# A change to a kernel

A Trainium2 kernel in raw Bass. Each change is traced through the code before it is run; then its result is given, and at the end why.

## The inputs

From the reference program:

~~~python
D_MODEL = 1024
BATCH = 1
SEQ = 256
DEPTH = 1
DEC_BATCH = 8
DEC_SEQ = 1
PAST_LEN = 2048
PAGE_SIZE = 128
N_HEADS = 16
QK_NOPE = 64
QK_ROPE = 32
QK_DIM = QK_NOPE + QK_ROPE
V_HEAD = 64
Q_LORA = 384
KV_LORA = 256
ROPE_THETA = 10000.0
CONV_CH = 1024
CONV_WIDTH = 31
CONV_BUF = CONV_WIDTH - 1
D_FF = 2816
N_BRANCH = 2
N_MOD = 9
Q_BLOCK = 128
EPS = 1e-6
IN_COLS = Q_LORA + KV_LORA + QK_ROPE + 2 * CONV_CH + N_BRANCH * D_MODEL
kernel_name = 'hybrid_mla_conformer_conv_macaron_step'
~~~

The reference program's inputs, by name, type and shape:

~~~text
x_prompt: float32 [1, 256, 1024]
x_sample: float32 [8, 1, 1024]
c_prompt: float32 [1, 1024]
c_sample: float32 [8, 1024]
cache_kv_latent: float32 [160, 128, 256]
cache_k_rope: float32 [160, 128, 32]
state_conv: float32 [8, 30, 1024]
page_table: int32 [8, 16]
w_ada: float32 [1024, 9216]
b_ada: float32 [9216]
g_norm_ffn1: float32 [1024]
w_ffn1_in: float32 [1024, 5632]
w_ffn1_out: float32 [2816, 1024]
g_norm_mix: float32 [1024]
w_in: float32 [1024, 4768]
g_q_lat: float32 [384]
w_uq: float32 [384, 16, 96]
g_q_head: float32 [96]
g_kv_lat: float32 [256]
w_uk: float32 [256, 16, 64]
w_uv: float32 [256, 16, 64]
g_k_head: float32 [96]
w_attn_out: float32 [16, 64, 1024]
w_dw: float32 [31, 1024]
b_dw: float32 [1024]
g_conv_norm: float32 [1024]
b_conv_norm: float32 [1024]
w_conv_out: float32 [1024, 1024]
w_out: float32 [1024, 1024]
g_norm_ffn2: float32 [1024]
w_ffn2_in: float32 [1024, 5632]
w_ffn2_out: float32 [2816, 1024]
~~~

## The kernel

This version passes the check below. Parts that the changes do not touch are left out, as marked.

~~~python
from contextlib import ExitStack
import numpy as np
import concourse.bass as bass
from concourse import mybir
F32 = mybir.dt.float32
F32R = mybir.dt.float32r
I32 = mybir.dt.int32
ALU = mybir.AluOpType
ACT = mybir.ActivationFunctionType
AX_X = mybir.AxisListType.X
ds = bass.ds
P = 128
D = 1024
KT = D // P
SEQ = 256
NB = 8
T = SEQ + NB
NT = 3
TILES = [(0, 128), (128, 128), (256, NB)]
H = 16
NOPE, ROPE, VH = 64, 32, 64
QK = NOPE + ROPE
QL, KL = 384, 256
LAT = QL + KL + ROPE
LT = (QL + KL) // P
FF = 2816
# ... lines 27 to 37 left out
SLOT = 1024
Q_FFN1_IN, Q_FFN1_OUT, Q_QKV, Q_UQV, Q_GATE, Q_AO, Q_CO, Q_WO, Q_FFN2_IN, Q_FFN2_OUT, Q_END = (
    0, 11, 17, 21, 25, 29, 31, 33, 35, 46, 52)
Q_GLU = (19, 20, 23, 24)
GLU_BANKS = ((4, 6), (4, 6), (0, 2), (2, 6))
LAT_BANK = 0
UQ_BANKS = ((2, 3, 4), (5, 6, 7), (0, 1, 2))
# ... lines 45 to 51 left out
ADA_BANK = [6, 2] * 5 + [6, 7, 6, 7, 6, 7, 3, 7]
# ... lines 53 to 55 left out
SF1, CF1, GF1, SM, CM, GM, SF2, CF2, GF2 = range(NMOD)
V_ADA, V_G1, V_GM, V_G2, V_BDW, V_GCN, V_BCN, V_GQH, V_GKH, V_N = 0, 72, 80, 88, 96, 104, 112, 120, 121, 122
# ... lines 58 to 63 stand in the diff
TAPS_FIRST = (2, 3, 3, 0, 2, 3, 0, 3, 3, 0, 3, 3, 0, 2, 2, 2)
GATE_PAGES = (3, 6, 9, 12)
# ... lines 66 to 87 left out
        self.eng, self.sem, self.n, self.i, self.step = eng, sem, 0, None, 0
    def done(self, ins):
        ins.then_inc(self.sem, 1)
        self.n += 1
    def value(self):
        return self.n if self.i is None else self.i * self.step + self.n
    def wait(self):
        self.eng.wait_ge(self.sem, self.value())
    def loop(self, i, step):
        self.i, self.step, self.at = i, step, self.n
# ... lines 98 to 100 left out
def decoder_layer(nc, x, out):
    ctx = ExitStack()
    with ctx:
        def sem(name):
            return ctx.enter_context(nc.semaphore(name))
        base = [1152]
        def sb(name, shape, dt=F32, at=None):
            size = 4 * int(np.prod(shape[1:]))
            size = (size + 31) // 32 * 32
            if at is None:
                at = base[0]
                base[0] += size
            assert at + size <= 229344, (name, at, size)
            return nc.alloc_sbuf_tensor_at(name, shape, dt, offset=at)
        ring = base[0]
        raw = sb("raw", [P, 4, SLOT])
        wH = sb("wH", [P, 4, SLOT], F32R)
        wL = sb("wL", [P, 4, SLOT], F32R)
# ... lines 119 to 124 left out
        epsc = sb("epsc", [P, 1])
        vecT = sb("vecT", [P, V_N])
        gbc = sb("gbc", [P, B_N])
# ... lines 128 to 137 left out
        ident = const[:, C_ID:C_ID + P]
        sel = const[:, C_SEL:C_SEL + H]
        W = base[0]
        X = W + 25088 + 17088
# ... lines 142 to 148 left out
        wukF = sb("wukF", [P, 2, D], at=X + 41152)
# ... lines 150 to 171 left out
        o = X
        lat = sb("lat", [P, NT, LAT], at=o)
# ... lines 174 to 180 stand in the diff
        krT = sb("krT", [P, 2, P], at=o + 12544)
        nsum = sb("nsum", [P, 2, NPG, H], at=o + 13568)
        krq = sb("krq", [P, NPG, ROPE], at=o + 15616)
        ssr = sb("ssr", [P, 2, NPG], at=o + 17664)
# ... lines 185 to 192 stand in the diff
        o += 32768
# ... lines 194 to 199 stand in the diff
        kTH = sb("kTH", [P, 2, KL], F32R, at=o)
        kTL = sb("kTL", [P, 2, KL], F32R, at=o + 2048)
# ... lines 202 to 216 left out
        kvTn = sb("kvTn", [P, 2, NB], at=o); o += 64
        krTn = sb("krTn", [ROPE, NB], at=o); o += 32
        qnT = sb("qnT", [P, H // 2, NB], at=o); o += 256
        qrT = sb("qrT", [P, H, NB], at=o); o += 512
        olat = sb("olat", [P, 2, H, NB], at=o); o += 1024 + 160
        krope = sb("krope", [P, NT, ROPE], at=o); o += 384
        ss6 = sb("ss6", [P, 6], at=o); o += 32
        ri6 = sb("ri6", [P, 6], at=o); o += 32
# ... lines 225 to 231 stand in the diff
        mx = sb("mx", [P, 2, H], at=o); o += 128
        rl = sb("rl", [P, 2, H], at=o)
# ... lines 234 to 238 left out
        junk = u[:, :, :].rearrange("p a b -> p (a b)")
# ... lines 240 to 242 left out
        SCORES = [(0, 0), (2, 320)]
        PS = ctx.enter_context(nc.psum_tensor("PS", [P, 8, 512], F32))
# ... lines 245 to 258 left out
        w_in = [sem(f"w_in{k}") for k in range(4)]
        w_hi, w_lo, w_used = sem("w_hi"), sem("w_lo"), sem("w_used")
        g_free = sem("g_free")
        sq_sum = sem("sq_sum")
        sq_done, ssq_ps, root_done, un_done, uh_done, u_ready = map(
# ... lines 264 to 269 stand in the diff
            ["lat", "k0", "k1", "k2", "wuk", "kt0", "kt1", "samples", "qabs",
             "qt0", "snew", "qt1", "zst"])}
        BY_ACT = {n: i + 1 for i, n in enumerate(
            ["k0", "k1", "k2", "v", "uq0", "uq1", "uq2", "wuk", "kt0", "kt1", "qabs", "qt0", "qt1"])}
        BY_DVE = {n: i + 1 for i, n in enumerate(["lat"])}
        def filled(eng, n):
            eng.wait_ge(use_ps, FILLED[n])
        def read(eng, n):
            eng.wait_ge(*((use_act, BY_ACT[n]) if n in BY_ACT else (use_dve, BY_DVE[n])))
        latH_done, latL_done, zst_done = sem("latH_done"), sem("latL_done"), sem("zst_done")
        new_sb = sem("new_sb")
        ss6_set, tok_ready, tok_sq, tok_ss, tok_root, tok_done = map(
            sem, ["ss6_set", "tok_ready", "tok_sq", "tok_ss", "tok_root", "tok_done"])
# ... lines 283 to 304 left out
        block = ctx.enter_context(nc.Block())
        def wview(w):
# ... lines 307 to 315 stand in the diff
                             ).then_inc(w_in[k], 16)
            def put(dst, src):
                sp.dma_start(dst, src).then_inc(written, 16)
# ... lines 319 to 360 left out
            def ffn_in(q0, w, first=False):
                v = wview(w)
                def quad(j, first=False, between=()):
                    for k in range(4):
                        col = (k // 2) * FF + 256 * j
# ... lines 366 to 379 left out
            def ffn_out(q0, w, between=()):
                v = wview(w)
                for n in range(24):
                    k0, k1 = OUT_KTS[n % 6]
                    col = 256 * (n // 6)
# ... lines 385 to 388 left out
            def pair_stage(q0, v, col0, pairs):
                with sp.Fori(0, pairs // 2) as i:
                    for n in range(4):
                        col = col0 + 512 * i + 256 * (n // 2)
                        chunk(q0 + i, n, v[:, 4 * (n % 2):4 * (n % 2) + 4, ds(col, 256)], 4, 256)
            ffn_in(Q_FFN1_IN, x["w_ffn1_in"], first=True)
            ffn_out(Q_FFN1_OUT, x["w_ffn1_out"],
                    [(i, c, min(n + c, 23)) for i, n in ((7, 7), (8, 10), (9, 14), (10, 16), (11, 20), (12, 23)) for c in range(4)])
# ... lines 397 to 417 stand in the diff
                if t < 2:
                    put(out["kv_latent_prompt"][0, t0:t0 + n, :], kv)
                    put(out["k_rope_prompt"][0, t0:t0 + n, :], kr)
                else:
# ... lines 422 to 428 stand in the diff
            def gate_quad(i):
                for n in range(4):
                    col = gate_col + 512 * i + 256 * (n // 2)
# ... lines 432 to 434 left out
            sp.wait_ge(w_used, 4 * Q_GATE)
# ... lines 436 to 460 left out
            sp.wait_ge(w_used, 4 * Q_CO)
            ada_load(ADA_ATTN + 1)
            wo = wview(x["w_out"])
            for i in range(2):
                for n in range(4):
                    col = 512 * i + 256 * (n % 2)
# ... lines 467 to 469 left out
            for half in range(2):
                c = slice(512 * half, 512 * half + 512)
                for t, (t0, n) in ((0, TILES[0]), (2, TILES[2])) if half else enumerate(TILES):
                    sp.wait_ge(fin_sb, NT * half + min(t, NT - 1 - half) + 1)
# ... lines 474 to 481 left out
        def _(pool):
            nc.gpsimd.memset(vrow[:, :], 0.0).then_inc(memz, 1)
            nc.gpsimd.memset(ones[:, :], 1.0).then_inc(memz, 1)
            nc.gpsimd.memset(epsc[:, :], EPS).then_inc(memz, 1)
            nc.gpsimd.memset(zbuf[:, :, 0:CW - 1], 0.0).then_inc(memz, 1)
            def early_sum(n):
                for kt in range(1, SUMMED[n] + 1):
                    pool.wait_ge(sq_done, KT * n + kt + 1)
                    nc.gpsimd.tensor_tensor(u[:, 0, :], u[:, 0, :], u[:, kt, :], ALU.add).then_inc(sq_sum, 1)
                    pool.wait_ge(sq_sum, sum(SUMMED[:n]) + kt)
            early_sum(0)
            early_sum(1)
            pool.wait_ge(ada_used, ADA_FFN)
            nc.gpsimd.memset(kvn[:, :], 0.0)
            nc.gpsimd.memset(qbd[:, :, :, :], 0.0).then_inc(memz, 1)
            pool.wait_ge(pv_ps, H)
            nc.gpsimd.memset(S[:, :, NPG, :], NEG).then_inc(memz, 1)
            own = Own(pool, own_pool)
            g = nc.gpsimd
# ... lines 501 to 512 left out
            def conv_sum(f_):
# ... lines 514 to 516 left out
                else:
                    pool.wait_ge(ysum_done, f_)
                    g.tensor_tensor(ysum[:, :], ysum[:, :], u[:, f_, :], ALU.add).then_inc(ysum_done, 1)
            pool.wait_ge(st_sb, 4)
            sample_rows(0)
            for b in range(NB):
# ... lines 523 to 526 left out
                nc.gpsimd.tensor_tensor(krq[:, :, :], kr, kr, ALU.mult).then_inc(kr_sq, 1)
# ... lines 528 to 536 left out
            for kt in range(1, KT):
                pool.wait_ge(ysq_done, kt + 1)
                g.tensor_tensor(mrg[:, 0, :], mrg[:, 0, :], mrg[:, kt, :], ALU.add).then_inc(ysq_sum, 1)
# ... lines 540 to 542 left out
        def _(act):
            own = Own(act, own_act)
            f = nc.scalar.activation
            def ahead(q, k, width=SLOT):
                act.wait_ge(w_used, 4 * q + k + 1)
                hi(q + 1, k, width)
            def hi(q, k, width):
                act.wait_ge(w_in[k], 16 * q + 16)
                f(wH[:, k, 0:width], raw[:, k, 0:width], ACT.Copy).then_inc(w_hi, 1)
            act.wait_ge(memz, 1)
            for name, at in (("g_q_lat", B_GQL), ("g_kv_lat", B_GKL), ("g_q_head", B_GQH), ("g_k_head", B_GKH)):
                z = x[name].rearrange("(r n) -> r n", r=1)
                act.dma_start(grow[0:1, at:at + z.shape[1]], z).then_inc(in_gain, 16)
            for name, r in (("b_ada", V_ADA), ("g_norm_ffn1", V_G1), ("g_norm_mix", V_GM), ("g_norm_ffn2", V_G2),
                            ("b_dw", V_BDW), ("g_conv_norm", V_GCN), ("b_conv_norm", V_BCN)):
                z = x[name].rearrange("(r n) -> r n", n=P)
                act.dma_start(vrow[r:r + z.shape[0], :], z).then_inc(in_vec, 16)
            for name, r in (("g_q_head", V_GQH), ("g_k_head", V_GKH)):
                act.dma_start(vrow[r:r + 1, 0:QK], x[name].rearrange("(r n) -> r n", r=1)).then_inc(in_vec, 16)
# ... lines 562 to 566 left out
            def squares(n, kts=range(KT)):
                for kt in kts:
                    f(u[:, kt, :], h[:, kt, :], ACT.Square).then_inc(sq_done, 1)
            def root(n, bank):
                act.wait_ge(ssq_ps, n + 1)
                f(rs[:, :], PS[:, bank, 0:T], ACT.Sqrt, bias=epsc[:, :], scale=1.0 / D).then_inc(root_done, 1)
            def shifted(n):
                act.wait_ge(un_done, 9 * n + 1)
                f(uH[:, :, SEQ:T], u[:, :, SEQ:T], ACT.Copy).then_inc(uh_done, 1)
                shift = (SF1, SM, SF2)[n]
                for kt in range(KT):
                    act.wait_ge(un_done, 9 * n + kt + 2)
                    f(uH[:, kt, 0:SEQ], u[:, kt, 0:SEQ], ACT.Identity,
                      bias=mod[:, KT * shift + kt, 0:1]).then_inc(uh_done, 1)
# ... lines 581 to 585 left out
            f(wdw[:, :, :].rearrange("p a b -> p (a b)"), PS[:, 7, 200:200 + KT * CW], ACT.Copy).then_inc(vec_sb, 1)
# ... lines 587 to 624 left out
            root(1, 2)
            shifted(1)
# ... lines 627 to 638 stand in the diff
            def gate(j):
                for m in range(2):
                    act.wait_ge(prod_done, FT + 2 * j + m + 1)
                    f(gsg[:, m, :], PS[:, GLU_BANKS[j][1] + m, 0:T], ACT.Sigmoid).then_inc(sg_done, 1)
            def latent_hi():
                filled(act, "lat")
                f(latH[:, 3:5, 0:SEQ], PS[:, LAT_BANK, :].rearrange("p (a n) -> p a n", a=2), ACT.Copy).then_inc(latH_done, 1)
                f(latH[:, 0:2, 0:SEQ], PS[:, LAT_BANK + 1, :].rearrange("p (a n) -> p a n", a=2), ACT.Copy).then_inc(latH_done, 1)
                f(latH[:, 2, 0:SEQ], PS[:, LAT_BANK + 2, 0:SEQ], ACT.Copy)
                f(latH[:, :, SEQ:T], PS[:, LAT_BANK + 2, SEQ:SEQ + LT * NB].rearrange("p (a n) -> p a n", a=LT), ACT.Copy
                  ).then_inc(latH_done, 1)
# ... lines 650 to 676 stand in the diff
                  ACT.Copy, scale=scale).then_inc(use_act, 1)
            ahead(Q_GLU[0], 0)
            ahead(Q_GLU[0], 1)
# ... lines 680 to 683 left out
            act.wait_ge(in_wuk, 16)
            f(wukH, wukF[:, :, :], ACT.Copy).then_inc(wukh_done, 1)
# ... lines 686 to 700 stand in the diff
                i_ = f(vtok[:, :, 512 * n:512 * n + 512], PS[:, V_BANKS[n]:V_BANKS[n] + 2, :], ACT.Copy)
# ... lines 702 to 709 stand in the diff
            ahead(Q_UQV + 1, 1)
            query_rows(1)
            ahead(Q_UQV + 1, 2)
            query_rows(2)
            ahead(Q_UQV + 1, 3)
            filled(act, "wuk")
            f(wukT[:, :, :].rearrange("p a b -> p (a b)"), PS[:, 4:8, :].rearrange("p a b -> p (a b)"),
# ... lines 717 to 723 stand in the diff
            ahead(Q_GLU[2], 1)
            gate(2)
            head_root(NT + 1, P)
# ... lines 727 to 730 left out
            act.wait_ge(w_used, 4 * Q_GLU[3] + 2)
# ... lines 732 to 736 left out
            i_.then_inc(use_act, 1)
            act.wait_ge(use_act, BY_ACT["qabs"])
            f(qaH[:, :, :, :], qabs[:, :, :, :], ACT.Copy).then_inc(qah_done, 1)
# ... lines 740 to 746 left out
            def state_columns(i):
                act.wait_ge(st_ps, i + 1)
                for n in range(2):
                    f(stbuf[:, 4 * n:4 * n + 4, 4 * i:4 * i + 4, :].rearrange("p f b t -> p f (b t)"),
                      PS[:, 6 + n, 0:480].rearrange("p (f c) -> p f c", f=4), ACT.Copy).then_inc(st_sb, 1)
            def turned(hd):
# ... lines 753 to 755 left out
                f(pTs[:, hd % 2, :], PS[:, 2 + hd % 2, 0:384], ACT.Copy).then_inc(pT_sb, 1)
# ... lines 757 to 769 left out
            def page_hi(pg, n):
# ... lines 771 to 774 left out
                f(kTH[:, n % 2, :], PS[:, 0, 0:KL], ACT.Copy).then_inc(kTH_done, 1)
            def page_sq(pg, n, s, b):
# ... lines 777 to 780 left out
                bank, c = SCORES[s]
# ... lines 782 to 787 left out
            def norm_roots(b, s):
                act.wait_ge(norm_sum, b + 1)
                f(nsum[:, s, :, :], nsum[:, s, :, :], ACT.Sqrt, bias=epsc[:, :], scale=1.0 / QK).then_inc(norm_root, 1)
# ... lines 791 to 850 left out
            for kt in range(KT):
                act.wait_ge(yn_done, kt + 1)
                f(u[:, kt, :], u[:, kt, :], ACT.Silu, scale=vecT[:, V_GCN + kt:V_GCN + kt + 1],
                  bias=vecT[:, V_BCN + kt:V_BCN + kt + 1]).then_inc(ysilu_done, 1)
# ... lines 855 to 892 left out
        def _(dve):
# ... lines 894 to 907 left out
            def scales(n):
                part, g = ((CF1, V_G1), (CM, V_GM), (CF2, V_G2))[n]
# ... lines 910 to 943 left out
            def mod_columns(i):
# ... lines 945 to 951 left out
                dve.sem_inc(mod_done, 1)
# ... lines 953 to 993 left out
            def residual(m, b, gate, g):
# ... lines 995 to 1004 left out
                v.tensor_tensor(hs, hs, tmp8[:, :, :], ALU.add).then_inc(g_free, 1)
            def ffn_out(q0, g0, gate, last):
                for n in range(24):
                    if n % 6 == 5:
                        dve.wait_ge(w_used, 4 * q0 + n + 1)
# ... lines 1010 to 1019 left out
            dve.sem_inc(ah_done, 2)
# ... lines 1021 to 1030 left out
            mod_columns(12)
            v.memset(ss6[:, :], 1.0).then_inc(ss6_set, 1)
# ... lines 1033 to 1038 stand in the diff
            def rotate(dst, src, t, n, heads):
                half = ROPE // 2
                cos = const[0:n, C_ROPE + 64 * t:C_ROPE + 64 * t + 32]
                sin = const[0:n, C_ROPE + 64 * t + 32:C_ROPE + 64 * t + 64]
                a, b_ = ropet[0:n, 0, 0:heads, :], ropet[0:n, 1, 0:heads, :]
                def bc(z):
                    return z.unsqueeze(1).to_broadcast([n, heads, z.shape[1]])
                own.done(v.tensor_tensor(a, src, bc(cos), ALU.mult))
                own.done(v.tensor_tensor(b_[:, :, 0:half], src[:, :, half:ROPE], bc(sin[:, 0:half]), ALU.mult))
                own.done(v.tensor_tensor(b_[:, :, half:ROPE], src[:, :, 0:half], bc(sin[:, half:ROPE]), ALU.mult))
                own.wait()
                return v.tensor_tensor(dst, a, b_, ALU.add)
            for i, t in enumerate((2, 0, 1)):
# ... lines 1052 to 1064 stand in the diff
            own.done(v.tensor_copy(kvn[0:NB, :], lat[0:NB, 2, QL:QL + KL]))
            def gated(j):
                dve.wait_ge(w_used, 4 * Q_GLU[j] + 4)
                for m in range(2):
                    dve.wait_ge(sg_done, FT + 2 * j + m + 1)
                    i_ = v.tensor_tensor(zbuf[:, 2 * j + m, CW - 1:CW - 1 + T], gsg[:, m, :],
                                         PS[:, GLU_BANKS[j][0] + m, 0:T], ALU.mult)
                    i_.then_inc(prod_done, 1)
                dve.wait_ge(prod_done, FT + 2 * j + 4)
# ... lines 1074 to 1110 stand in the diff
                filled(dve, "samples")
                own.done(v.tensor_copy(qnT[:, :, :], PS[:, 4, 0:64].rearrange("p (a b) -> p a b", b=NB)))
                own.done(v.tensor_copy(qrT[:, :, :], PS[:, 4, 64:192].rearrange("p (a b) -> p a b", b=NB)))
                own.wait()
                dve.sem_inc(rest_sb, 1)
                dve.wait_ge(memz, 5)
                for j in range(4):
                    a = slice(32 * j, 32 * j + 32)
                    own.done(v.tensor_copy(qbd[a, :, j, :].rearrange("p b h -> p h b"), qrT[a, :, :]))
                own.wait()
                dve.sem_inc(rest_sb, 1)
# ... lines 1122 to 1125 left out
            v.tensor_tensor(latL[:, 3:5, 0:SEQ], PS[:, LAT_BANK, :].rearrange("p (a n) -> p a n", a=2),
                            latH[:, 3:5, 0:SEQ].bitcast(F32), ALU.subtract).then_inc(latL_done, 1)
            dve.wait_ge(latH_done, 2)
            v.tensor_tensor(latL[:, 0:2, 0:SEQ], PS[:, LAT_BANK + 1, :].rearrange("p (a n) -> p a n", a=2),
                            latH[:, 0:2, 0:SEQ].bitcast(F32), ALU.subtract).then_inc(latL_done, 1)
            dve.wait_ge(latH_done, 3)
            v.tensor_tensor(latL[:, 2, 0:SEQ], PS[:, LAT_BANK + 2, 0:SEQ], latH[:, 2, 0:SEQ].bitcast(F32), ALU.subtract
                            ).then_inc(latL_done, 1)
            v.tensor_tensor(latL[:, :, SEQ:T], PS[:, LAT_BANK + 2, SEQ:SEQ + LT * NB].rearrange("p (a n) -> p a n", a=LT),
# ... lines 1135 to 1140 stand in the diff
            dve.sem_inc(use_dve, 1)
# ... lines 1142 to 1148 stand in the diff
            for k in range(4):
                ahead(Q_GLU[1], k, SLOT if k < 2 else 768)
# ... lines 1151 to 1155 left out
            head_norm(0, ktok[0][:, :, :], P).then_inc(tok_done, 1)
# ... lines 1157 to 1159 left out
            head_norm(1, ktok[1][:, :, :], P).then_inc(tok_done, 1)
# ... lines 1161 to 1176 left out
            head_norm(NT + 1, qtok[:, 0, :, :], P).then_inc(tok_done, 1)
            head_sum(NT + 2, P)
            ahead(Q_GLU[2], 2)
            head_norm(NT + 2, qtok[:, 1, :, :], P).then_inc(tok_done, 1)
# ... lines 1181 to 1191 left out
            dve.sem_inc(rest_sb, 1)
# ... lines 1193 to 1195 left out
            def mask_max(hd):
# ... lines 1197 to 1204 left out
                v.tensor_reduce(nm[:, s, 1:2], sS[:, s, 128:384], AX_X, ALU.max, negate=True).then_inc(nmax, 1)
            def heads_out(g):
# ... lines 1207 to 1213 left out
                v.tensor_tensor(otok[:, :, hs, :], PS[:, 4 + g % 2, :].rearrange("p (t h d) -> p t h d", t=2, h=4),
                                rl[:, :, hs].unsqueeze(3).to_broadcast([P, 2, 4, VH]), ALU.mult).then_inc(o_sb, 1)
# ... lines 1216 to 1225 left out
            def page_sum(pg, n, s):
                dve.wait_ge(knsq_done, pg + 3)
                v.tensor_reduce(nsum[:, s, n, :], sqb[:, n % 2, :].rearrange("p (h d) -> p h d", h=H),
                                AX_X, ALU.add).then_inc(knsum_done, 1)
# ... lines 1230 to 1442 left out
        def _(pe):
            mm = nc.tensor.matmul
            tr = nc.tensor.transpose
            def product(dst, a, b, start, stop):
                mm(dst, a[0], b[0], start=start, stop=False)
                mm(dst, a[0], b[1], start=False, stop=False)
                return mm(dst, a[1], b[0], start=False, stop=stop)
# ... lines 1450 to 1472 left out
            for kt in range(KT):
# ... lines 1474 to 1476 left out
                bank = (0, 1, 4, 5)[kt % 4]
# ... lines 1478 to 1487 left out
            def mod_rows(i):
                slot, use = ADA_SLOT[i], ADA_SLOT[:i].count(ADA_SLOT[i]) + 1
                bank = ADA_BANK[i]
                if bank in ADA_BANK[:i]:
                    pe.wait_ge(mod_turned, max(k for k in range(i) if ADA_BANK[k] == bank) + 1)
# ... lines 1493 to 1507 left out
            mm(PS[:, 5, 0:B_N - 512], ones[0:1, :], grow[0:1, 512:B_N], start=True, stop=True).then_inc(gain_ps, 1)
# ... lines 1509 to 1557 left out
            def pairs(q0, g0, mov, lo_, hi_):
                with pe.Fori(lo_, hi_) as j:
                    for m in range(2):
                        pe.wait_ge(g_free, g0 + 2 * j + m + 1)
# ... lines 1562 to 1577 stand in the diff
            def lat_t(dst, t, c0, w):
                n = TILES[t][1]
# ... lines 1580 to 1586 stand in the diff
                for t in range(2):
                    lat_t(PS[:, LAT_BANK, SEQ * i + P * t:SEQ * i + P * t + P], t, QL + P * i, P)
# ... lines 1589 to 1602 left out
            for t, (t0, n) in enumerate(TILES):
                if t == 0:
# ... lines 1605 to 1611 stand in the diff
                                     (wukH[:, kt, 512 * c:512 * c + 512], wukL[:, kt, 512 * c:512 * c + 512]),
                                     kt == 0, kt == 1)
                i_.then_inc(use_ps, 1)
            for n_ in range(2):
                pe.wait_ge(w_lo, 4 * Q_UQV + n_ + 1)
# ... lines 1617 to 1624 left out
                i_.then_inc(w_used, 1)
            for n_ in range(6):
                q, k = Q_UQV + (n_ + 2) // 4, (n_ + 2) % 4
# ... lines 1628 to 1640 stand in the diff
                    at = KL * j + 128 * kt
                    i_ = tr(PS[:, 4 + at // 512, at % 512:at % 512 + 128], wukF[:, kt, 128 * j:128 * j + 128], ident)
# ... lines 1643 to 1647 left out
            for t, before in ((0, "uq2"), (1, "wuk")):
                read(pe, before)
                pe.wait_ge(tok_done, t + 1)
                by_head(4 * t, ktok[t])
            read(pe, "kt0")
            glu(2, 0)
            glu(2, 1)
# ... lines 1655 to 1664 stand in the diff
            glu(3, 1)
            read(pe, "wuk")
# ... lines 1667 to 1694 left out
            def scores(hd):
# ... lines 1696 to 1699 left out
                mm(PS[:, b, 128:384], qT[:, hd, 128:256], kT[:, hd, :], start=True, stop=True).then_inc(sc_ps, 1)
# ... lines 1701 to 1719 left out
            def values(hd):
# ... lines 1721 to 1729 left out
                mm(PS[:, b, c], pTs[:, hd % 2, 256:384], vtok[:, 1, vc], start=False, stop=True).then_inc(pv_ps, 1)
            def denominator(b, s):
                pe.wait_ge(lsum_done, b + 1)
                mm(PS[:, 0, 448:448 + H], ones[:, :], lsum[:, s, :], start=True, stop=True).then_inc(den_ps, 1)
# ... lines 1734 to 1911 left out
~~~

## The check

Each version is built for the chip and then run in the instruction-level simulator with its race detector on. The run must end, and the outputs must be finite and agree with the reference within bounds. A version can fail by a data race, a semaphore race, a deadlock, NaN or inf, wrong values, a read of memory that it has not written, or a refusal by the build. The simulator fills memory that was never written with NaN and refuses most reads of bytes that still belong to an earlier tile.

## Change 1, to the kernel above

~~~diff
--- before.py
+++ after.py
@@ -58,6 +58,8 @@
 B_GQL, B_GKL, B_GQH, B_GKH, B_N = 0, 384, 640, 736, 832
 C_ID, C_MASK, C_ROPE, C_NEW, C_SEL, C_N = 0, 128, 512, 704, 832, 848
 QUAD = 32
+STRIPS = [slice(QUAD * g, QUAD * g + NB) for g in range(4)]
+LATQ = LAT // 4
 SUMMED = (4, 5, 3)
 FIN_BANKS = ((2, 3), (6, 7), (0, 1))
 TAPS = (0, 1, 1, 0, 2, 2, 1, 3, 2, 4, 2, 4, 2, 4, 1, 2)
@@ -174,7 +176,8 @@
         latH = sb("latH", [P, LT, T], F32R, at=o + 8064)
         latL = sb("latL", [P, LT, T], F32R, at=o + 8064 + 5280)
         ropet = sb("ropet", [P, 2, H, ROPE], at=o + 8064)
-        qnrow = sb("qnrow", [NB, H, NOPE], at=o + 12160)
+        qnrow = sb("qnrow", [P, H // 4, NOPE], at=o + 12160)
+        qr4 = sb("qr4", [P, H // 4, 4, ROPE], at=o + 13184)
         otok = sb("otok", [P, 2, H, VH], at=o)
         mrg = sb("mrg", [P, KT, T], at=o + 8448)
         kr2 = sb("kr2", [P, 2, NPG, ROPE], at=o + 8448)
@@ -185,8 +188,10 @@
         o += 18624
         qT = sb("qT", [QK, H, SEQ], at=o)
         kT = sb("kT", [QK, H, SEQ], at=o + 16384)
-        ktok = [sb(f"ktok{t}", [P, H, QK], at=a) for t, a in enumerate([o, o + 6144, o + 16384])]
-        qr4 = sb("qr4", [NB, H, 4, ROPE], at=o)
+        ktok = [sb(f"ktok{t}", [P, H, QK], at=a) for t, a in enumerate([o, o + 6144])]
+        ktokS = sb("ktokS", [P, H // 4, QK], at=o + 16384)
+        lqTn = sb("lqTn", [P, 3, NB], at=o + 16384 + 1568)
+        hssS = sb("hssS", [P, H // 4], at=o + 16384 + 1536)
         kv2 = sb("kv2", [P, 2 * NPG, KL], at=o)
         sig = sb("sig", [P, 2 * KT, T], at=o)
         fin = sb("fin", [P, NT, D], at=W)
@@ -194,6 +199,7 @@
         qtok = sb("qtok", [P, NT, H, QK], at=o)
         sS = sb("sS", [P, 2, 384], at=o + 8192)
         pS = sb("pS", [P, 2, 384], at=o + 11264)
+        qtokS = qtok[:, 2, 0:H // 4, :]
         pTs = sb("pTs", [P, 2, 384], at=o + 14336)
         zst = sb("zst", [CW - 1 + NB, D], at=X + 14208)
         ctmp = sb("ctmp", [P, 2, T], at=o)
@@ -225,7 +231,7 @@
         hss = sb("hss", [P, 6, H], at=o); o += 384
         hrs = sb("hrs", [P, 6, H], at=o); o += 384
         gqk = sb("gqk", [P, 1], at=o); o += 32
-        gqkb = sb("gqkb", [NB, QK], at=o); o += 384
+        gqkb = sb("gqkb", [P, QK], at=o); o += 384
         nm = sb("nm", [P, 2, 2], at=o); o += 32
         o += 64
         ls = sb("ls", [P, 2, H], at=o)
@@ -264,6 +270,8 @@
             sem, ["sq_done", "ssq_ps", "root_done", "un_done", "uh_done", "u_ready"])
         sg_done, prod_done, ah_done = sem("sg_done"), sem("prod_done"), sem("ah_done")
         lat_sq, lat_root, lat_ready = sem("lat_sq"), sem("lat_root"), sem("lat_ready")
+        lat_rows = sem("lat_rows")
+        uq_in = [sem(f"uq_in{k}") for k in range(4)]
         use_ps = sem("use_ps")
         use_act, use_dve = sem("use_act"), sem("use_dve")
         FILLED = {n: i + 1 for i, n in enumerate(
@@ -307,9 +315,11 @@
             return w.rearrange("(k p) n -> p k n", p=P)
         @block.sync
         def _(sp):
-            def chunk(q, k, src, n_k, width, first=False):
+            def chunk(q, k, src, n_k, width, first=False, used=False):
                 if first:
                     sp.wait_ge(ada_used, 1)
+                elif used:
+                    sp.wait_ge(w_used, 4 * q + k - 3)
                 else:
                     sp.wait_ge(w_lo, 4 * q + k - 3)
                 sp.dma_start(raw[:, k, 0:n_k * width].rearrange("p (k n) -> p k n", k=n_k), src
@@ -397,21 +407,29 @@
             win = wview(x["w_in"])
             for i in range(2):
                 for k in range(4):
-                    chunk(Q_QKV + i, k, win[:, 4 * i + k:4 * i + k + 1, 0:LAT], 1, LAT)
+                    chunk(Q_QKV + i, k, win[:, 4 * i + k:4 * i + k + 1, 0:LAT], 1, LAT, used=i > 0)
             sp.wait_ge(w_used, 4 * Q_QKV)
             sp.dma_start(wukF[:, :, :], x["w_uk"].rearrange("(k p) h d -> p k (h d)", p=P)).then_inc(in_wuk, 16)
             def glu_quad(j):
                 for k in range(4):
                     col = LAT + (1 - k // 2) * D + 256 * j
-                    chunk(Q_GLU[j], k, win[:, 4 * (k % 2):4 * (k % 2) + 4, col:col + 256], 4, 256)
-            uq = x["w_uq"].rearrange("(k p) h d -> p k (h d)", p=P)
+                    chunk(Q_GLU[j], k, win[:, 4 * (k % 2):4 * (k % 2) + 4, col:col + 256], 4, 256, used=j in (0, 2))
+            uq = x["w_uq"].rearrange("(k p) (g h) d -> p k g (h d)", p=P, g=4)
+            def query_chunk(n):
+                k = (n + 2) % 4
+                q = Q_UQV + (n + 2) // 4
+                sp.wait_ge(w_used, 4 * q + k - 3)
+                for m in range(2):
+                    sp.dma_start(raw[:, k, 0:768].rearrange("p (k g c) -> p k g c", k=3, g=2)[:, :, m, :],
+                                 uq[:, :, 2 * (n % 2) + m, P * (n // 2):P * (n // 2) + P]
+                                 ).then_inc(w_in[k] if m else uq_in[k], 16)
             uv = x["w_uv"].rearrange("(k p) h d -> p k (h d)", p=P)
             glu_quad(0)
             glu_quad(1)
             for n in range(2):
                 chunk(Q_UQV, n, uv[:, :, 512 * n:512 * n + 512], 2, 512)
             for n in range(2):
-                chunk(Q_UQV, 2 + n, uq[:, :, 256 * n:256 * n + 256], 3, 256)
+                query_chunk(n)
             sp.wait_ge(lat_ready, NT)
             for t, (t0, n) in enumerate(TILES):
                 kv, kr = lat[0:n, t, QL:QL + KL], krope[0:n, t, :]
@@ -422,7 +440,7 @@
                     put(out["kv_latent_sample"].rearrange("b o n -> (b o) n"), kv)
                     put(out["k_rope_sample"].rearrange("b o n -> (b o) n"), kr)
             for n in range(2, 6):
-                chunk(Q_UQV + 1, n - 2, uq[:, :, 256 * n:256 * n + 256], 3, 256)
+                query_chunk(n)
             glu_quad(2)
             glu_quad(3)
             gate_col = LAT + 2 * D
@@ -627,12 +645,15 @@
             for q, k in [(Q_QKV + i // 4, i % 4) for i in range(8)]:
                 ahead(q, k, LAT if q == Q_QKV else SLOT)
             act.wait_ge(ss6_set, 1)
-            for t in (2, 0, 1):
+            for t in (0, 1, 2):
                 n = TILES[t][1]
                 own.wait()
-                f(junk[0:n, 0:QL], PS[0:n, 2 * t, 0:QL], ACT.Square, scale=QL ** -0.5,
-                  accum_out=ss6[0:n, 2 * t:2 * t + 1])
-                own.done(f(junk[0:n, 512:512 + KL], PS[0:n, 2 * t + 1, 0:KL], ACT.Square, scale=KL ** -0.5,
+                zq, zk = PS[0:n, 2 * t, 0:QL], PS[0:n, 2 * t + 1, 0:KL]
+                if t == 2:
+                    act.wait_ge(lat_rows, 4)
+                    zq, zk = lat[0:n, t, 0:QL], lat[0:n, t, QL:QL + KL]
+                f(junk[0:n, 0:QL], zq, ACT.Square, scale=QL ** -0.5, accum_out=ss6[0:n, 2 * t:2 * t + 1])
+                own.done(f(junk[0:n, 512:512 + KL], zk, ACT.Square, scale=KL ** -0.5,
                            accum_out=ss6[0:n, 2 * t + 1:2 * t + 2]))
             own.wait()
             f(ss6[:, :], ss6[:, :], ACT.Sqrt, bias=epsc[:, :]).then_inc(lat_root, 1)
@@ -650,27 +671,36 @@
             def key_rows(t):
                 n = TILES[t][1]
                 filled(act, f"k{t}")
+                if t == 2:
+                    f(ktokS[:, :, 0:NOPE], PS[:, 4, 0:256].rearrange("p (h d) -> p h d", d=NOPE), ACT.Copy
+                      ).then_inc(use_act, 1)
+                    return
                 f(ktok[t][0:n, :, 0:NOPE], PS[0:n, 2 * t:2 * t + 2, :].rearrange("p a (h d) -> p (a h) d", d=NOPE),
                   ACT.Copy).then_inc(use_act, 1)
             def query_rows(p):
                 act.wait_ge(w_used, 4 * Q_UQV + 2 * p + 4)
-                for t in range(NT):
-                    m = TILES[t][1]
-                    i_ = f(qtok[0:m, t, :, :].rearrange("p h d -> p (h d)")[:, 512 * p:512 * p + 512],
-                           PS[0:m, UQ_BANKS[p][t], :], ACT.Copy)
-                i_.then_inc(use_act, 1)
+                for t in range(2):
+                    f(qtok[:, t, :, :].rearrange("p (g h) d -> p g (h d)", g=4)[:, :, P * p:P * p + P],
+                      PS[:, UQ_BANKS[p][t], :].rearrange("p (g c) -> p g c", g=4), ACT.Copy)
+                f(qtokS.rearrange("p h d -> p (h d)")[:, P * p:P * p + P], PS[:, UQ_BANKS[p][2], 0:P], ACT.Copy
+                  ).then_inc(use_act, 1)
             def head_sq(i, tok, n):
                 act.wait_ge(tok_sq, i + 1)
-                f(junk[0:n, 0:H * QK], tok, ACT.Square).then_inc(tok_ss, 1)
+                f(junk[:, 0:n * QK], tok.rearrange("p h d -> p (h d)"), ACT.Square).then_inc(tok_ss, 1)
             def head_root(i, n):
+                z = hss[0:n, i, 0:H // 4 if i == NT else H]
                 act.wait_ge(tok_root, 2 * i + 1)
-                f(hss[0:n, i, :], hss[0:n, i, :], ACT.Sqrt, bias=epsc[0:n, :], scale=1.0 / QK).then_inc(tok_root, 1)
+                f(z, z, ACT.Sqrt, bias=epsc[0:n, :], scale=1.0 / QK).then_inc(tok_root, 1)
             def key_sq(t):
-                head_sq(t, ktok[t][0:TILES[t][1], :, :], TILES[t][1])
+                if t == 2:
+                    head_sq(t, ktokS[:, :, :], H // 4)
+                else:
+                    head_sq(t, ktok[t][:, :, :], H)
             def query_sq(i):
-                t = (2, 0, 1)[i]
-                n = TILES[t][1]
-                head_sq(NT + i, qtok[0:n, t, :, :].rearrange("p h d -> p (h d)"), n)
+                if i == 0:
+                    head_sq(NT, qtokS, H // 4)
+                else:
+                    head_sq(NT + i, qtok[:, i - 1, :, :], H)
             def by_head(name, dst, t, b, scale=1.0):
                 filled(act, name)
                 f(dst[:, :, 128 * t:128 * t + 128], PS[0:QK, b:b + 4, :].rearrange("p a (h n) -> p (a h) n", n=128),
@@ -686,15 +716,19 @@
             ahead(Q_GLU[1], 0)
             ahead(Q_GLU[1], 1)
             gate(1)
+            act.wait_ge(uq_in[2], 16)
             ahead(Q_GLU[1], 2, 768)
+            act.wait_ge(uq_in[3], 16)
             ahead(Q_GLU[1], 3, 768)
             key_rows(0)
             key_sq(0)
             key_rows(1)
             head_root(0, P)
             key_rows(2)
+            act.wait_ge(uq_in[0], 16)
             ahead(Q_UQV, 0, 768)
             key_sq(1)
+            act.wait_ge(uq_in[1], 16)
             ahead(Q_UQV, 1, 768)
             act.wait_ge(w_used, 4 * Q_UQV + 2)
             for n in range(2):
@@ -702,8 +736,10 @@
             i_.then_inc(use_act, 1)
             head_root(1, P)
             key_sq(2)
+            act.wait_ge(uq_in[2], 32)
             ahead(Q_UQV, 2, 768)
             head_root(2, NB)
+            act.wait_ge(uq_in[3], 32)
             ahead(Q_UQV, 3, 768)
             query_rows(0)
             ahead(Q_UQV + 1, 0)
@@ -717,7 +753,7 @@
               ACT.Copy).then_inc(use_act, 1)
             query_sq(0)
             by_head("kt0", kT, 0, 0)
-            head_root(NT, NB)
+            head_root(NT, P)
             query_sq(1)
             by_head("kt1", kT, 1, 4)
             ahead(Q_GLU[2], 0)
@@ -1033,6 +1069,9 @@
             for i in range(8):
                 q, k = Q_QKV + i // 4, i % 4
                 ahead(q, k, LAT if q == Q_QKV else SLOT)
+            dve.wait_ge(w_used, 4 * Q_QKV + 8)
+            for g, a in enumerate(STRIPS):
+                v.tensor_copy(lat[0:NB, 2, LATQ * g:LATQ * g + LATQ], PS[a, 4, 0:LATQ]).then_inc(lat_rows, 1)
             dve.wait_ge(lat_root, 1)
             own.done(v.reciprocal(ri6[:, :], ss6[:, :]))
             own.wait()
@@ -1052,13 +1091,17 @@
                 n = TILES[t][1]
                 if i >= 1:
                     dve.wait_ge(lat_ready, i)
-                v.scalar_tensor_tensor(out=lat[0:n, t, 0:QL], in0=PS[0:n, 2 * t, 0:QL],
+                zq, zk, zr = PS[0:n, 2 * t, 0:QL], PS[0:n, 2 * t + 1, 0:KL], PS[0:n, 2 * t + 1, KL:KL + ROPE]
+                if t == 2:
+                    dve.wait_ge(lat_rows, 4)
+                    zq, zk, zr = lat[0:n, t, 0:QL], lat[0:n, t, QL:QL + KL], lat[0:n, t, QL + KL:LAT]
+                v.scalar_tensor_tensor(out=lat[0:n, t, 0:QL], in0=zq,
                                        scalar=ri6[0:n, 2 * t:2 * t + 1], in1=gbc[0:n, B_GQL:B_GQL + QL],
                                        op0=ALU.mult, op1=ALU.mult)
-                v.scalar_tensor_tensor(out=lat[0:n, t, QL:QL + KL], in0=PS[0:n, 2 * t + 1, 0:KL],
+                v.scalar_tensor_tensor(out=lat[0:n, t, QL:QL + KL], in0=zk,
                                        scalar=ri6[0:n, 2 * t + 1:2 * t + 2], in1=gbc[0:n, B_GKL:B_GKL + KL],
                                        op0=ALU.mult, op1=ALU.mult)
-                rotate(krope[0:n, t:t + 1, :], PS[0:n, 2 * t + 1, KL:KL + ROPE].unsqueeze(1), t, n, 1
+                rotate(krope[0:n, t:t + 1, :], zr.unsqueeze(1), t, n, 1
                        ).then_inc(lat_ready, 1)
             dve.wait_ge(lat_ready, NT)
             dve.wait_ge(memz, 5)
@@ -1074,37 +1117,54 @@
                 dve.sem_inc(g_free, 1)
             def head_sum(i, n):
                 dve.wait_ge(tok_ss, i + 1)
+                if i in (2, NT):
+                    z = hssS[:, :] if i == 2 else hss[:, i, 0:H // 4]
+                    own.done(v.tensor_reduce(z, junk[:, 0:H // 4 * QK].rearrange("p (h d) -> p h d", h=H // 4),
+                                             AX_X, ALU.add))
+                    own.wait()
+                    if i == 2:
+                        for g, a in enumerate(STRIPS):
+                            own.done(v.tensor_copy(hss[0:NB, i, 4 * g:4 * g + 4], hssS[a, :]))
+                        own.wait()
+                    dve.sem_inc(tok_root, 1)
+                    return
                 v.tensor_reduce(hss[0:n, i, :], junk[0:n, 0:H * QK].rearrange("p (h d) -> p h d", h=H),
                                 AX_X, ALU.add).then_inc(tok_root, 1)
             def head_inverse(i, n):
                 dve.wait_ge(tok_root, 2 * i + 2)
-                own.done(v.reciprocal(hrs[0:n, i, :], hss[0:n, i, :]))
+                m = H // 4 if i == NT else H
+                own.done(v.reciprocal(hrs[0:n, i, 0:m], hss[0:n, i, 0:m]))
                 own.wait()
             def head_norm(i, tok3, n):
                 head_inverse(i, n)
-                return v.tensor_tensor(tok3, tok3, hrs[0:n, i, :].unsqueeze(2).to_broadcast([n, H, QK]), ALU.mult)
+                m = H // 4 if i == NT else H
+                return v.tensor_tensor(tok3, tok3, hrs[0:n, i, 0:m].unsqueeze(2).to_broadcast([n, m, QK]), ALU.mult)
             def key_rope(t):
                 n = TILES[t][1]
                 read(dve, f"k{t}")
+                if t == 2:
+                    for a in STRIPS:
+                        own.done(v.tensor_copy(ktokS[a, :, NOPE:QK],
+                                               krope[0:NB, 2, :].unsqueeze(1).to_broadcast([NB, H // 4, ROPE])))
+                    own.wait()
+                    dve.sem_inc(tok_sq, 1)
+                    return
                 own.done(v.tensor_copy(ktok[t][0:n, :, NOPE:QK], krope[0:n, t, :].unsqueeze(1).to_broadcast([n, H, ROPE])))
                 own.wait()
                 dve.sem_inc(tok_sq, 1)
             def query_rope(t):
-                n = TILES[t][1]
-                part = qtok[0:n, t, :, NOPE:QK]
-                own.done(rotate(part, part, t, n, H))
+                part = qtokS[:, :, NOPE:QK] if t == 2 else qtok[:, t, :, NOPE:QK]
+                own.done(rotate(part, part, t, P, H // 4 if t == 2 else H))
                 own.wait()
                 dve.sem_inc(tok_sq, 1)
             def samples_norm():
-                q_ = qtok[0:NB, 2, :, :]
-                own.done(head_norm(NT, q_, NB))
-                own.wait()
-                own.done(v.tensor_tensor(q_, q_, gqkb[:, :].unsqueeze(1).to_broadcast([NB, H, QK]), ALU.mult))
-                own.wait()
-                own.done(v.tensor_copy(qnrow[:, :, :], qtok[0:NB, 2, :, 0:NOPE]))
-                filled(dve, "kt1")
+                own.done(head_norm(NT, qtokS, P))
+                own.wait()
+                own.done(v.tensor_tensor(qtokS, qtokS, gqkb[:, :].unsqueeze(1).to_broadcast([P, H // 4, QK]), ALU.mult))
+                own.wait()
+                own.done(v.tensor_copy(qnrow[:, :, :], qtokS[:, :, 0:NOPE]))
                 for r in range(4):
-                    own.done(v.tensor_copy(qr4[:, :, r, :], qtok[0:NB, 2, :, NOPE:QK]))
+                    own.done(v.tensor_copy(qr4[:, :, r, :], qtokS[:, :, NOPE:QK]))
                 own.wait()
                 dve.sem_inc(tok_done, 1)
             def samples_q():
@@ -1135,6 +1195,8 @@
                             latH[:, :, SEQ:T].bitcast(F32), ALU.subtract).then_inc(latL_done, 1)
             own.done(v.tensor_copy(kvTn[:, :, :], PS[:, LAT_BANK + 2, SEQ + 3 * NB:SEQ + 5 * NB].rearrange(
                 "p (a n) -> p a n", a=2)))
+            own.done(v.tensor_copy(lqTn[:, :, :], PS[:, LAT_BANK + 2, SEQ:SEQ + 3 * NB].rearrange(
+                "p (a n) -> p a n", a=3)))
             own.done(v.tensor_copy(krTn[:, :], PS[0:ROPE, LAT_BANK + 2, SEQ + 5 * NB:SEQ + 6 * NB]))
             dve.wait_ge(latL_done, 4)
             own.wait()
@@ -1142,7 +1204,7 @@
             dve.wait_ge(wukh_done, 1)
             v.tensor_tensor(wukL, wukF[:, :, :], wukH.bitcast(F32), ALU.subtract).then_inc(wukl_done, 1)
             own.done(v.tensor_tensor(gqk[:, :], vecT[:, V_GQH:V_GQH + 1], vecT[:, V_GKH:V_GKH + 1], ALU.mult))
-            own.done(v.tensor_tensor(gqkb[:, :], gbc[0:NB, B_GQH:B_GQH + QK], gbc[0:NB, B_GKH:B_GKH + QK], ALU.mult))
+            own.done(v.tensor_tensor(gqkb[:, :], gbc[:, B_GQH:B_GQH + QK], gbc[:, B_GKH:B_GKH + QK], ALU.mult))
             own.wait()
             own.done(v.tensor_scalar(gqkb[:, :], gqkb[:, :], SCALE, None, ALU.mult))
             v.tensor_scalar(gqk[:, :], gqk[:, :], SCALE, None, ALU.mult).then_inc(rest_sb, 1)
@@ -1562,16 +1624,22 @@
                         pair(q0 + j, [(0, 2 * m), (0, 2 * m + 1)], [(0, 4), (4, 8)], 4 * ((g0 + m) % 2), mov, KT)
             ffn_in(Q_FFN1_IN, G_FFN1_IN, 0)
             ffn_out(Q_FFN1_OUT, G_FFN1_OUT, 1)
+            def strips(dst, a, parts, start, stop):
+                for g in range(4):
+                    i_ = mm(dst[STRIPS[g], :], a, parts[g], start=start, stop=stop)
+                return i_
             for kt in range(KT):
                 q, k = Q_QKV + kt // 4, kt % 4
                 pe.wait_ge(w_lo, 4 * q + k + 1)
                 pe.wait_ge(u_ready, KT + 1 + kt + 2)
-                for t, (t0, n) in enumerate(TILES):
+                for t, (t0, n) in enumerate(TILES[0:2]):
                     a = (uH[:, kt, t0:t0 + n], uL[:, kt, t0:t0 + n])
                     product(PS[0:n, 2 * t, 0:QL], a, (wH[:, k, 0:QL], wL[:, k, 0:QL]), kt == 0, kt == KT - 1)
-                    i_ = product(PS[0:n, 2 * t + 1, 0:LAT - QL], a, (wH[:, k, QL:LAT], wL[:, k, QL:LAT]),
-                                 kt == 0, kt == KT - 1)
-                i_.then_inc(w_used, 1)
+                    product(PS[0:n, 2 * t + 1, 0:LAT - QL], a, (wH[:, k, QL:LAT], wL[:, k, QL:LAT]),
+                            kt == 0, kt == KT - 1)
+                strips(PS[:, 4, 0:LATQ], u[:, kt, SEQ:T],
+                       [raw[:, k, LATQ * g:LATQ * g + LATQ] for g in range(4)], kt == 0, kt == KT - 1
+                       ).then_inc(w_used, 1)
             def glu(j, part):
                 za, zb = GLU_BANKS[j]
                 pair(Q_GLU[j], [(0, 2 * part), (0, 2 * part + 1)], [(0, 4), (4, 8)], zb if part == 0 else za, (uH, uL), KT)
@@ -1580,7 +1648,7 @@
                 return tr(dst, lat[0:n, t, c0:c0 + w], ident[0:n, 0:n])
             pe.wait_ge(mod_turned, ADA_FFN)
             glu(0, 0)
-            pe.wait_ge(lat_ready, 1)
+            pe.wait_ge(lat_rows, 4)
             glu(0, 1)
             pe.wait_ge(lat_ready, NT)
             for i in range(2):
@@ -1605,7 +1673,10 @@
                     read(pe, "lat")
                 if t == 2:
                     pe.wait_ge(g_free, G_GLU + 4)
-                for c in range(2):
+                    for kt in range(2):
+                        i_ = strips(PS[:, 4, 0:256], kvTn[:, kt, :],
+                                    [wukF[:, kt, 256 * g:256 * g + 256] for g in range(4)], kt == 0, kt == 1)
+                for c in range(2 if t < 2 else 0):
                     for kt in range(2):
                         i_ = product(PS[0:n, 2 * t + c, :],
                                      (latH[:, 3 + kt, t0:t0 + n], latL[:, 3 + kt, t0:t0 + n]),
@@ -1628,13 +1699,18 @@
                 if n_ % 2 == 0:
                     read(pe, ("k2", "v", "uq0")[n_ // 2])
                 pe.wait_ge(w_lo, 4 * q + k + 1)
-                for t, (t0, n) in enumerate(TILES):
+                for t, (t0, n) in enumerate(TILES[0:2]):
                     bank, c0 = UQ_BANKS[n_ // 2][t], 256 * (n_ % 2)
                     for kt in range(3):
-                        i_ = product(PS[0:n, bank, c0:c0 + 256], (latH[:, kt, t0:t0 + n], latL[:, kt, t0:t0 + n]),
-                                     (wH[:, k, 256 * kt:256 * kt + 256], wL[:, k, 256 * kt:256 * kt + 256]),
-                                     kt == 0, kt == 2)
-                i_.then_inc(w_used, 1)
+                        product(PS[0:n, bank, c0:c0 + 256], (latH[:, kt, t0:t0 + n], latL[:, kt, t0:t0 + n]),
+                                (wH[:, k, 256 * kt:256 * kt + 256], wL[:, k, 256 * kt:256 * kt + 256]),
+                                kt == 0, kt == 2)
+                for kt in range(3 if n_ % 2 else 0):
+                    i_ = strips(PS[:, UQ_BANKS[n_ // 2][2], 0:P], lqTn[:, kt, :],
+                                [raw[:, k - 1 + m, 256 * kt + P * e:256 * kt + P * e + P]
+                                 for m in range(2) for e in range(2)], kt == 0, kt == 2)
+                if n_ % 2:
+                    i_.then_inc(w_used, 2)
             read(pe, "uq1")
             for j in range(H // 2):
                 for kt in range(2):
@@ -1655,10 +1731,13 @@
             read(pe, "kt1")
             pe.wait_ge(tok_done, 3)
             for j in range(H // 2):
-                tr(PS[:, 4, NB * j:NB * j + NB], qnrow[:, 2 * j:2 * j + 2, :].rearrange("p a d -> p (a d)"), ident[0:NB, 0:NB])
+                a = STRIPS[j // 2]
+                tr(PS[:, 4, NB * j:NB * j + NB],
+                   qnrow[a, 2 * (j % 2):2 * (j % 2) + 2, :].rearrange("p a d -> p (a d)"), ident[a, a])
             for hd in range(H):
+                a = STRIPS[hd // 4]
                 i_ = tr(PS[:, 4, 64 + NB * hd:64 + NB * hd + NB],
-                        qr4[:, hd, :, :].rearrange("p r d -> p (r d)"), ident[0:NB, 0:NB])
+                        qr4[a, hd % 4, :, :].rearrange("p r d -> p (r d)"), ident[a, a])
             i_.then_inc(use_ps, 1)
             glu(3, 0)
             pe.wait_ge(sg_done, FT + 6)
~~~

### Trace

1. Hunks in order.
- Constants: STRIPS = partitions 0:8, 32:40, 64:72, 96:104. LATQ = 168.
- Buffers: qnrow [P,4,64] at X+12160, qr4 [P,4,4,32] at X+13184, ktok cut to two, ktokS, hssS and lqTn placed inside kT, qtokS a view of qtok, gqkb on 128 partitions.
- Semaphores: lat_rows and uq_in[0..3].
- sp: some refills wait on w_used, and query chunks become two DMAs each.
- ACT: squares order 0,1,2; new key_rows, query_rows, head_sq and head_root; uq_in waits.
- DVE: lat copied from strips of bank 4; the t == 2 latent is taken from lat; head functions on 4 heads; filled("kt1") removed; lqTn copied; gqkb widened.
- PE: strips() for latent, key and query samples; lat_rows wait; sample transposes from four row strips.

2. Raw reuse. PE now reads `raw[:, k, LATQ*g...]` in the latent product. Q_QKV = 17. The refill for q=18 waits w_used 4*18+k-3 = 69+k, which is chunk (17,k) used. Glu quad 0 (q=19) waits 73+k, chunk (18,k). Glu quad 1 (q=20) keeps w_lo, and its predecessor in raw is read only by the hi/lo splits. Every slot PE reads raw is guarded.

3. Query counts, Q_UQV = 21. query_chunk(0): k=2, q=21, wait 83. n=1: k=3, wait 84. n=2: k=0, q=22, wait 85. n=4: k=2, wait 87. n=5: k=3, wait 88. PE adds 2 after each odd n_, so w_used goes 86, 88, 90, 92. Can the skipped 87 block? `ahead(Q_UQV, 2, 768)` waits 87, so n_=1 must finish, and that needs w_lo 88. The hi of (21,3) comes from `ahead(Q_GLU[1], 3, 768)`, earlier on ACT, and the DVE twin is in the printed loop over k. `ahead(Q_UQV+1, 0)` waits 89, met at 90. It needs hi of (22,1), issued by `ahead(Q_UQV, 1, 768)` earlier. The pair for 92 needs "uq0" and (22,3), both earlier too. Glu quad 2 waits 89+k. No cycle shows.

4. Two DMAs per query chunk. m=0 increments uq_in[k] and m=1 increments w_in[k], so w_in keeps 16 per chunk. ACT waits uq_in[2] and [3] at 16, [0] and [1] at 16, then [2] and [3] at 32. The second DMA on uq_in[2] starts only after w_used 87, past ACT's first wait. One semaphore never has two query DMAs in flight.

5. Layout. Chunk n carries groups 2*(n%2)+m, columns 128*(n//2). The prompt product puts them at c0 = 256*(n_%2), so a bank is four groups of 128, as query_rows reads it. For samples at n_=3, k=1: raw slots 0,1 give groups 0,1,2,3. Three parts of 128 make 384 = 4 heads of 96. The mapping is right.

6. Latent strips. Output [8,168] at partitions 32g of bank 4, K=128. Each strip is its own quadrant, so the four start flags clear separate zero regions, as the Trainium skill's page "PSUM — Partial Sum Buffer" describes. DVE waits w_used 4*17+8 = 76, then copies four strips to lat[0:8,2]. Glu(0,1) writes banks 4 and 5 only after lat_rows 4. ACT and the in-place normalisation also wait for 4. ACT overwrites junk, an alias of u, after its ahead loop waited w_used 76, so PE's reads of `u[:, kt, SEQ:T]` are over.

7. kvTn (8 columns) against 256 columns of wukF per group goes to bank 4, columns 0:256. key_rows(2) reads all 128 partitions; the rows between strips hold glu(1,1)'s finished output, finite. query_rows likewise reads stale rows of banks 4, 7 and 2.

8. ktokS columns 64:96 are written only at STRIPS, yet head_sq(2) squares all partitions. Were the other rows ever written? The bytes at ktokS belong to the X region, whose earlier buffers are in left-out lines. Only strip rows of hssS are copied onward, so no output takes these values. This stays open.

9. hssS and lqTn sit at +1536 and +1568, past ktokS's 1536 bytes. kt0's write of kT comes after head_root(2), which waits for the hssS copies, and after PE has passed the last lqTn read. The overlap is ordered.

10. rotate for qtokS now reads const rows 0:128 at t=2. Whether rows 32, 64 and 96 hold the sample angles is in left-out construction. That cannot be settled here.

11. filled("kt1") removed. qr4 once lay over ktok0; now it spans X+13184 to X+15232, over latL, whose reads ended with the query products. The old guard's alias is gone.

12. Sample transposes. `a = STRIPS[j // 2]`, source `qnrow[a, ...]`, identity `ident[a, a]`, destination `PS[:, 4, NB*j : NB*j+NB]`. The 8x8 identity block is right, and so is the head order: j=0,1 rows 0; j=2,3 rows 32; j=4,5 rows 64; j=6,7 rows 96. K=8, so the start partition picks row tile 0, 32, 64 or 96, while M=128 makes every output cover all four quadrants of bank 4. j=1 (row tile 0) and j=2 (row tile 32) follow directly on PE with no wait, each writing 8 fp32 columns. The same holds at hd=3→4, 7→8 and 11→12.

13. Does PE's order close this? The page "TensorE: Matmul & The Clock Gate" says tiles in different row groups run concurrently with starts about 4 ns apart. The PSUM page says different row tiles may not access one bank at the same time, that software must synchronise them, and that 4 or more fp32 columns gave the collision error. Before the change all sources started at partition 0, one row tile. Nothing between the transposes is a wait; the only increment is on the last. Disjoint columns do not help, since the conflict goes by bank and quadrant.

14. The column strips of steps 6 and 7 differ: one full set of rows, separate column tiles, separate quadrants. That form is allowed.

15. Weighing. Semaphore counts, layout and aliases hold on printed lines. Open points are the unwritten rows of ktokS and the angle rows of const. The supported fault is the unordered writes to bank 4 from four row tiles, present at each strip change. Whether the race detector models row tiles is uncertain, so a pass stays quite possible. The forecast is a PSUM bank conflict in the sample transposes.

Verdict before the run: it fails with a data race (chance of passing: 46 in 100).

### Result

The version read memory that it had not written, or went out of bounds.

~~~text
RuntimeError: Attempt to read data for sbuf tensor ktokS_118 (id: 75) accessed memory that's potentially conflicting with
  - aL_98 (line 116, 
~~~

## Trying a fix

Step 8 left this fault open. `ktokS_118` is what `head_sq(2)` squares on every partition, and the unwritten rows of columns 64:96 likely still belong to `aL_98`, whose declaration is left out. The message is cut after `line 116`. Those rows need a write before `tok_sq` rises.

~~~diff
--- before.py
+++ after.py
@@ -1144,4 +1144,6 @@
                 read(dve, f"k{t}")
                 if t == 2:
+                    own.done(v.memset(ktokS[:, :, NOPE:QK], 0.0))
+                    own.wait()
                     for a in STRIPS:
                         own.done(v.tensor_copy(ktokS[a, :, NOPE:QK],
~~~

The memset fills columns 64:96 on all 128 partitions after `read(dve, "k2")`; `own.wait()` orders the strip copies behind it, and `tok_sq` still rises by one. ACT already writes columns 0:64 on all rows. No space or `tok_sq` count changes. The remaining risks lie later: the rotation angles in rows 32, 64 and 96 of `const`, and the sample transposes from four row strips into bank 4. Chance of passing: 66 in 100.

The patched version failed with a data race.

~~~text
PsumBankConflict: PSUM bank conflict (core 0): PE WRITE(PS) and the earlier PE WRITE(PS) both use PSUM bank 4, partitions 0-31, and nothing orders them: the earlier instruction is PE instruction #2732 and engine PE is only synchronized with PE instructions through #2634. PSUM collision: two Tensor Engine matmuls from different row tiles (stationary operands at SBUF partitions 0 and 32, tiling mode 32x128) write the same PSUM bank quadrant (partitions 0-127 and 0-127) without ordering. The PE array runs different row tiles of one tiling mode concurrently; on trn2 this is NRT error 1004 (PSUM_COLLISION) at 4 or more fp32 columns per matmul and silently wrong sums at 1-2 columns. Order the two with a semaphore wait, or put them on different banks. (neuron-cc's scheduler fences such pairs, in a pass concourse does not run; Tile serializes the accesses to each PSUM bank.)
[cut]
~~~

### A second try, on top of the first

The first fault is gone, and the run now reaches one it hid, the one steps 12 and 13 name. The message puts PE's two writes in bank 4, operands at partitions 0 and 32, mode `32x128`; #2732 is the earlier write, #2634 the last PE is synchronized with. Its end is cut. `a = STRIPS[j // 2]` moves the source rows at j = 2, 4 and 6. The `hd` loop moves them back from 96 to 0 at hd = 0, then on at 4, 8 and 12: seven changes, no wait. Each output spans all partitions of bank 4, so disjoint columns do not help. A repair must make each change wait for the writes before it. Grouping both kinds of transpose by strip leaves three changes, each closed by a semaphore. Other banks would also move what `samples_q` reads.

~~~diff
--- before.py
+++ after.py
@@ -272,4 +272,5 @@
         lat_sq, lat_root, lat_ready = sem("lat_sq"), sem("lat_root"), sem("lat_ready")
         lat_rows = sem("lat_rows")
+        strip_tr = sem("strip_tr")
         uq_in = [sem(f"uq_in{k}") for k in range(4)]
         use_ps = sem("use_ps")
@@ -1733,13 +1734,14 @@
             read(pe, "kt1")
             pe.wait_ge(tok_done, 3)
-            for j in range(H // 2):
-                a = STRIPS[j // 2]
-                tr(PS[:, 4, NB * j:NB * j + NB],
-                   qnrow[a, 2 * (j % 2):2 * (j % 2) + 2, :].rearrange("p a d -> p (a d)"), ident[a, a])
-            for hd in range(H):
-                a = STRIPS[hd // 4]
-                i_ = tr(PS[:, 4, 64 + NB * hd:64 + NB * hd + NB],
-                        qr4[a, hd % 4, :, :].rearrange("p r d -> p (r d)"), ident[a, a])
-            i_.then_inc(use_ps, 1)
+            for g, a in enumerate(STRIPS):
+                if g:
+                    pe.wait_ge(strip_tr, g)
+                for j in range(2 * g, 2 * g + 2):
+                    tr(PS[:, 4, NB * j:NB * j + NB],
+                       qnrow[a, 2 * (j % 2):2 * (j % 2) + 2, :].rearrange("p a d -> p (a d)"), ident[a, a])
+                for hd in range(4 * g, 4 * g + 4):
+                    i_ = tr(PS[:, 4, 64 + NB * hd:64 + NB * hd + NB],
+                            qr4[a, hd % 4, :, :].rearrange("p r d -> p (r d)"), ident[a, a])
+                i_.then_inc(strip_tr if g < 3 else use_ps, 1)
             glu(3, 0)
             pe.wait_ge(sg_done, FT + 6)
~~~

Each strip's last transpose raises `strip_tr`, and PE waits for 1, 2 and 3 before the next strip, so no two row tiles write bank 4 unordered. Every transpose keeps its source and columns, and `use_ps` still rises once, after hd = 15. The waits count only earlier increments, so they cannot block. One semaphore is added. The unprinted angle rows of `const` at 32, 64 and 96 remain the main risk, since wrong values would show only at the end. Chance of passing: 77 in 100.

The patched version passed the check.

The run confirms both patches in the simulator; the patched version was not run on a chip. Both cure their faults. The memset defines rows that no output uses. Two phrases fail. "A repair must make each change wait": the message also allows different banks. "Each strip's last transpose raises `strip_tr`": only the first three do, and the fourth raises `use_ps`.

## Why change 1 failed

The check refuses most reads of bytes that still belong to an earlier tile, whether or not an output uses them. Before the change, `key_sq` squared `ktok[t][0:TILES[t][1], :, :]`, for the samples the rows 0:8 that `key_rows` and `key_rope` had both filled.

The second fault falls under the bank rule of the Trainium skill's page "PSUM — Partial Sum Buffer": queue order does not separate two row tiles of one tiling mode that write one bank and quadrant. Before the change every sample transpose read from partition 0.

On a chip this fault alone, the first one, looks harmless in the printed lines. Square and the free-axis reduce keep each partition to itself, and only `hssS[a, :]` of the strips is copied on.

The trace in hindsight. Step 8 found the exact place of the first failure, noted that no output takes the values, and left the point open; step 15 did not rank it as a failure. The two printed writers and the one full-tile read made this failure the one to forecast, though left-out lines could still have held a write.

Steps 12 and 13 named the second fault, which the first one hid: the run after the first patch stopped on it. That also settles the doubt in step 15, since the detector does model row tiles. The patched version passed with the angle rows of step 10 as they were, so they did not cause a failure.

Step 11 is slightly off. `qr4` starts at X+13184 and `latL` at X+13344, so its first 160 bytes lie over `latH`. Those bytes belong to block 4, which the key and value products read and the query products do not. The conclusion is unchanged, since PE runs the key and value products before the query products.

To carry over. When a tile is spread over row strips and a later instruction reads all its partitions, list for each column range which rows were written under that name; for most reads a gap over an older buffer fails this check even if no output uses the result. When PE then takes operands from those strips, look for a wait or an explicit drain wherever two row tiles of one tiling mode write the same quadrant of one PSUM bank.
